# Low-part split of the normalised convolution output moved from GpSimd to the Vector engine, with the semaphores and weight-split loop around it, plus a step increment in the attention transposes

A Trainium2 kernel in raw Bass, reviewed for correctness before it was run.

## The reference

~~~python
import jax
import jax.numpy as jnp
from jax import lax
import numpy as np
D_MODEL = 1024
BATCH = 1
SEQ = 1024
DEPTH = 2
DEC_BATCH = 8
DEC_SEQ = 16
PAST_LEN = 1024
CHUNK = 64
A_HEADS = 8
A_KV_HEADS = 2
A_GROUP = A_HEADS // A_KV_HEADS
HEAD_DIM = 64
A_Q = A_HEADS * HEAD_DIM
A_KV = A_KV_HEADS * HEAD_DIM
WINDOW = 128
WIN_CHUNKS = WINDOW // CHUNK
ROPE_DIM = HEAD_DIM // 4
ROPE_THETA = 500000.0
CONV_CH = D_MODEL // 2
CONV_W = 31
M_HEADS = 4
M_WIDTH = D_MODEL
M_DIM = M_WIDTH // M_HEADS
QK_CONV_W = 4
D_FF = 4 * D_MODEL
EVEN_IN = A_Q + 2 * A_KV + 2 * CONV_CH
EVEN_MIX = A_Q + CONV_CH
ODD_IN = 4 * M_WIDTH + 2 * M_HEADS
N_EVEN = (DEPTH + 1) // 2
N_ODD = DEPTH // 2
EPS = 1e-6
kernel_name = 'hybrid_streaming_swa_conformer_mlstm_step'
def rmsnorm(x, g):
    xf = x.astype(jnp.float32)
    y = xf * lax.rsqrt(jnp.mean(xf * xf, axis=-1, keepdims=True) + EPS)
    return (y * g.astype(jnp.float32)).astype(x.dtype)
def layernorm(x, g, b):
    xf = x.astype(jnp.float32)
    xc = xf - jnp.mean(xf, axis=-1, keepdims=True)
    y = xc * lax.rsqrt(jnp.mean(xc * xc, axis=-1, keepdims=True) + EPS)
    return (y * g.astype(jnp.float32) + b.astype(jnp.float32)).astype(x.dtype)
def partial_rope(x, pos):
    half = ROPE_DIM // 2
    inv = ROPE_THETA ** (-jnp.arange(half, dtype=jnp.float32) / half)
    ang = pos.astype(jnp.float32)[:, None] * inv[None, :]
    cos = jnp.cos(ang)[:, None, :]
    sin = jnp.sin(ang)[:, None, :]
    xr = x[..., :ROPE_DIM].astype(jnp.float32)
    x1, x2 = xr[..., :half], xr[..., half:]
    rot = jnp.concatenate([x1 * cos - x2 * sin, x2 * cos + x1 * sin], axis=-1)
    return jnp.concatenate([rot.astype(x.dtype), x[..., ROPE_DIM:]], axis=-1)
def causal_dwconv(u_ext, w, b):
    out = lax.conv_general_dilated(u_ext, w[:, None, :].astype(u_ext.dtype), window_strides=(1,),
                                   padding='VALID', dimension_numbers=('NWC', 'WIO', 'NWC'),
                                   feature_group_count=u_ext.shape[-1])
    return out + b.astype(out.dtype)
def sink_attention(q, k, v, mask, sink):
    b, nb, lq, _, dh = q.shape
    qg = q.reshape(b, nb, lq, A_KV_HEADS, A_GROUP, dh)
    s = jnp.einsum('bnqhgd,bnkhd->bnhgqk', qg, k, preferred_element_type=jnp.float32) * (HEAD_DIM ** -0.5)
    s = jnp.where(mask[None, :, None, None], s, -jnp.inf)
    sk = sink.astype(jnp.float32).reshape(A_KV_HEADS, A_GROUP, 1, 1)
    mx = jnp.maximum(jnp.max(s, axis=-1, keepdims=True), sk)
    p = jnp.exp(s - mx)
    p = p / (jnp.sum(p, axis=-1, keepdims=True) + jnp.exp(sk - mx))
    o = jnp.einsum('bnhgqk,bnkhd->bnqhgd', p.astype(v.dtype), v)
    return o.reshape(b, nb, lq, A_HEADS, dh)
def swa_prompt(q, k, v, sink):
    b, s_len, h, dh = q.shape
    nc = s_len // CHUNK
    pad = WIN_CHUNKS * CHUNK
    kp = jnp.pad(k, ((0, 0), (pad, 0), (0, 0), (0, 0)))
    vp = jnp.pad(v, ((0, 0), (pad, 0), (0, 0), (0, 0)))
    kb = jnp.concatenate([kp[:, j * CHUNK:j * CHUNK + s_len].reshape(b, nc, CHUNK, A_KV_HEADS, dh)
                          for j in range(WIN_CHUNKS + 1)], axis=2)
    vb = jnp.concatenate([vp[:, j * CHUNK:j * CHUNK + s_len].reshape(b, nc, CHUNK, A_KV_HEADS, dh)
                          for j in range(WIN_CHUNKS + 1)], axis=2)
    n_keys = (WIN_CHUNKS + 1) * CHUNK
    cidx = jnp.arange(nc)[:, None, None]
    kblk = (jnp.arange(n_keys) // CHUNK)[None, None, :]
    mask = jnp.broadcast_to(cidx + kblk - WIN_CHUNKS >= 0, (nc, CHUNK, n_keys))
    o = sink_attention(q.reshape(b, nc, CHUNK, h, dh), kb, vb, mask, sink)
    return o.reshape(b, s_len, h, dh)
def swa_sample(q, k_all, v_all, sink):
    t = q.shape[1]
    mask = jnp.ones((1, t, k_all.shape[1]), dtype=bool)
    return sink_attention(q[:, None], k_all[:, None], v_all[:, None], mask, sink)[:, 0]
def even_mixer(hn, pos, conv_hist, kv_hist, w_in, sink, cw, cb, lng, lnb, w_out):
    bsz, t, _ = hn.shape
    z = hn @ w_in
    q = partial_rope(z[..., :A_Q].reshape(bsz, t, A_HEADS, HEAD_DIM), pos)
    k = partial_rope(z[..., A_Q:A_Q + A_KV].reshape(bsz, t, A_KV_HEADS, HEAD_DIM), pos)
    v = z[..., A_Q + A_KV:A_Q + 2 * A_KV].reshape(bsz, t, A_KV_HEADS, HEAD_DIM)
    glu_a, glu_g = jnp.split(z[..., A_Q + 2 * A_KV:], 2, axis=-1)
    u = glu_a * jax.nn.sigmoid(glu_g)
    if kv_hist is None:
        o = swa_prompt(q, k, v, sink)
        k_all, v_all = k, v
    else:
        k_all = jnp.concatenate([kv_hist[0].astype(k.dtype), k], axis=1)
        v_all = jnp.concatenate([kv_hist[1].astype(v.dtype), v], axis=1)
        o = swa_sample(q, k_all, v_all, sink)
    u_ext = jnp.concatenate([conv_hist.astype(u.dtype), u], axis=1)
    c = jax.nn.silu(layernorm(causal_dwconv(u_ext, cw, cb), lng, lnb))
    y = jnp.concatenate([o.reshape(bsz, t, A_Q), c], axis=-1) @ w_out
    return y, k_all[:, -WINDOW:], v_all[:, -WINDOW:], u_ext[:, -(CONV_W - 1):]
def mlstm_chunk(carry, inp):
    c_st, n_st, m_st = carry
    q, k, v, ig, lf = inp
    length = q.shape[1]
    b = jnp.cumsum(lf, axis=1)
    a = b + m_st[:, None, :]
    dmat = b[:, :, None, :] - b[:, None, :, :] + ig[:, None, :, :]
    causal = jnp.tril(jnp.ones((length, length), dtype=bool))
    dmat = jnp.where(causal[None, :, :, None], dmat, -jnp.inf)
    m_t = jnp.maximum(a, jnp.max(dmat, axis=2))
    w_inter = jnp.exp(a - m_t)
    s = jnp.einsum('bthd,bshd->btsh', q, k) * jnp.exp(dmat - m_t[:, :, None, :])
    num = jnp.einsum('btsh,bshe->bthe', s, v) + w_inter[..., None] * jnp.einsum('bhed,bthd->bthe', c_st, q)
    den = jnp.sum(s, axis=2) + w_inter * jnp.einsum('bhd,bthd->bth', n_st, q)
    h = num / jnp.maximum(jnp.abs(den), jnp.exp(-m_t))[..., None]
    b_end = b[:, -1]
    dec = b_end[:, None, :] - b + ig
    m_new = jnp.maximum(b_end + m_st, jnp.max(dec, axis=1))
    w_s = jnp.exp(dec - m_new[:, None, :])
    w_c = jnp.exp(b_end + m_st - m_new)
    c_new = w_c[..., None, None] * c_st + jnp.einsum('bsh,bshe,bshd->bhed', w_s, v, k)
    n_new = w_c[..., None] * n_st + jnp.einsum('bsh,bshd->bhd', w_s, k)
    return (c_new, n_new, m_new), h
def mlstm_mixer(hn, qk_hist, c0, n0, m0, chunked, w_in, qkc_w, qkc_b, b_i, b_f, norm_g, w_out):
    bsz, t, _ = hn.shape
    z = hn @ w_in
    qk_ext = jnp.concatenate([qk_hist.astype(z.dtype), z[..., :2 * M_WIDTH]], axis=1)
    qk = jax.nn.silu(causal_dwconv(qk_ext, qkc_w, qkc_b)).astype(jnp.float32)
    q = qk[..., :M_WIDTH].reshape(bsz, t, M_HEADS, M_DIM)
    k = qk[..., M_WIDTH:].reshape(bsz, t, M_HEADS, M_DIM) * (M_DIM ** -0.5)
    v = z[..., 2 * M_WIDTH:3 * M_WIDTH].astype(jnp.float32).reshape(bsz, t, M_HEADS, M_DIM)
    o_gate = jax.nn.sigmoid(z[..., 3 * M_WIDTH:4 * M_WIDTH].astype(jnp.float32))
    gates = z[..., 4 * M_WIDTH:].astype(jnp.float32)
    ig = gates[..., :M_HEADS] + b_i.astype(jnp.float32)
    lf = jax.nn.log_sigmoid(gates[..., M_HEADS:] + b_f.astype(jnp.float32))
    carry = (c0.astype(jnp.float32), n0.astype(jnp.float32), m0.astype(jnp.float32))
    if chunked:
        nc = t // CHUNK
        def to_chunks(a):
            return jnp.swapaxes(a.reshape((bsz, nc, CHUNK) + a.shape[2:]), 0, 1)
        carry, h = lax.scan(mlstm_chunk, carry, (to_chunks(q), to_chunks(k), to_chunks(v), to_chunks(ig), to_chunks(lf)))
        h = jnp.swapaxes(h, 0, 1).reshape(bsz, t, M_HEADS, M_DIM)
    else:
        carry, h = mlstm_chunk(carry, (q, k, v, ig, lf))
    h = h * lax.rsqrt(jnp.mean(h * h, axis=-1, keepdims=True) + EPS) * norm_g.astype(jnp.float32).reshape(M_HEADS, M_DIM)
    y = (h.reshape(bsz, t, M_WIDTH) * o_gate).astype(hn.dtype) @ w_out
    return y, qk_ext[:, -(QK_CONV_W - 1):], carry[0], carry[1], carry[2]
def sq_relu_ffn(x, g, w1, w2):
    h = jax.nn.relu(rmsnorm(x, g) @ w1)
    return (h * h) @ w2
def setup_inputs(seed: int = 0) -> dict:
    key = jax.random.key(seed)
    ks = jax.random.split(key, 32)
    def nrm(k, shape, scale):
        return jax.random.normal(k, shape, jnp.float32) * scale
    swa_rows = min(WINDOW, PAST_LEN)
    return {
        'x_prompt': nrm(ks[0], (BATCH, SEQ, D_MODEL), 1.0),
        'x_sample': nrm(ks[1], (DEC_BATCH, DEC_SEQ, D_MODEL), 1.0),
        'cache_swa_k': nrm(ks[2], (N_EVEN, DEC_BATCH, swa_rows, A_KV_HEADS, HEAD_DIM), 1.0),
        'cache_swa_v': nrm(ks[3], (N_EVEN, DEC_BATCH, swa_rows, A_KV_HEADS, HEAD_DIM), 1.0),
        'state_conv': nrm(ks[4], (N_EVEN, DEC_BATCH, CONV_W - 1, CONV_CH), 0.5),
        'state_qk_conv': nrm(ks[5], (N_ODD, DEC_BATCH, QK_CONV_W - 1, 2 * M_WIDTH), 1.0),
        'state_mlstm_C': nrm(ks[6], (N_ODD, DEC_BATCH, M_HEADS, M_DIM, M_DIM), 0.05),
        'state_mlstm_n': nrm(ks[7], (N_ODD, DEC_BATCH, M_HEADS, M_DIM), 0.5),
        'state_mlstm_m': nrm(ks[8], (N_ODD, DEC_BATCH, M_HEADS), 0.5),
        'norm_mix_g': 1.0 + nrm(ks[9], (DEPTH, D_MODEL), 0.02),
        'norm_ffn_g': 1.0 + nrm(ks[10], (DEPTH, D_MODEL), 0.02),
        'norm_out_g': 1.0 + nrm(ks[11], (D_MODEL,), 0.02),
        'w_in_even': nrm(ks[12], (N_EVEN, D_MODEL, EVEN_IN), D_MODEL ** -0.5),
        'attn_sink': nrm(ks[13], (N_EVEN, A_HEADS), 0.5),
        'conv_w': nrm(ks[14], (N_EVEN, CONV_W, CONV_CH), CONV_W ** -0.5),
        'conv_b': nrm(ks[15], (N_EVEN, CONV_CH), 0.02),
        'conv_ln_g': 1.0 + nrm(ks[16], (N_EVEN, CONV_CH), 0.02),
        'conv_ln_b': nrm(ks[17], (N_EVEN, CONV_CH), 0.02),
        'w_out_even': nrm(ks[18], (N_EVEN, EVEN_MIX, D_MODEL), EVEN_MIX ** -0.5),
        'w_in_odd': nrm(ks[19], (N_ODD, D_MODEL, ODD_IN), D_MODEL ** -0.5),
        'qk_conv_w': nrm(ks[20], (N_ODD, QK_CONV_W, 2 * M_WIDTH), QK_CONV_W ** -0.5),
        'qk_conv_b': nrm(ks[21], (N_ODD, 2 * M_WIDTH), 0.02),
        'gate_b_i': nrm(ks[22], (N_ODD, M_HEADS), 0.1),
        'gate_b_f': 3.0 + nrm(ks[23], (N_ODD, M_HEADS), 0.5),
        'mlstm_norm_g': 1.0 + nrm(ks[24], (N_ODD, M_WIDTH), 0.02),
        'w_out_odd': nrm(ks[25], (N_ODD, M_WIDTH, D_MODEL), M_WIDTH ** -0.5),
        'w_ff1': nrm(ks[26], (DEPTH, D_MODEL, D_FF), D_MODEL ** -0.5),
        'w_ff2': nrm(ks[27], (DEPTH, D_FF, D_MODEL), 0.5 * D_FF ** -0.5),
    }
def reference(x_prompt, x_sample, cache_swa_k, cache_swa_v, state_conv, state_qk_conv, state_mlstm_C,
              state_mlstm_n, state_mlstm_m, norm_mix_g, norm_ffn_g, norm_out_g, w_in_even, attn_sink, conv_w,
              conv_b, conv_ln_g, conv_ln_b, w_out_even, w_in_odd, qk_conv_w, qk_conv_b, gate_b_i, gate_b_f,
              mlstm_norm_g, w_out_odd, w_ff1, w_ff2):
    bp, s_len, _ = x_prompt.shape
    bs, t_len, _ = x_sample.shape
    pos_p = jnp.arange(s_len, dtype=jnp.int32)
    pos_s = PAST_LEN + jnp.arange(t_len, dtype=jnp.int32)
    xp, xs = x_prompt, x_sample
    kp_l, vp_l, cvp_l, qkp_l, cp_l, np_l, mp_l = [], [], [], [], [], [], []
    ks_l, vs_l, cvs_l, qks_l, cs_l, ns_l, ms_l = [], [], [], [], [], [], []
    for l in range(DEPTH):
        if l % 2 == 0:
            i = l // 2
            prm = (w_in_even[i], attn_sink[i], conv_w[i], conv_b[i], conv_ln_g[i], conv_ln_b[i], w_out_even[i])
            yp, kp, vp, cvp = even_mixer(rmsnorm(xp, norm_mix_g[l]), pos_p,
                                         jnp.zeros((bp, CONV_W - 1, CONV_CH), xp.dtype), None, *prm)
            ys, ks_, vs_, cvs = even_mixer(rmsnorm(xs, norm_mix_g[l]), pos_s, state_conv[i],
                                           (cache_swa_k[i], cache_swa_v[i]), *prm)
            kp_l.append(kp); vp_l.append(vp); cvp_l.append(cvp)
            ks_l.append(ks_); vs_l.append(vs_); cvs_l.append(cvs)
        else:
            j = l // 2
            prm = (w_in_odd[j], qk_conv_w[j], qk_conv_b[j], gate_b_i[j], gate_b_f[j], mlstm_norm_g[j], w_out_odd[j])
            yp, qkp, cpn, npn, mpn = mlstm_mixer(rmsnorm(xp, norm_mix_g[l]),
                                                 jnp.zeros((bp, QK_CONV_W - 1, 2 * M_WIDTH), xp.dtype),
                                                 jnp.zeros((bp, M_HEADS, M_DIM, M_DIM), jnp.float32),
                                                 jnp.zeros((bp, M_HEADS, M_DIM), jnp.float32),
                                                 jnp.zeros((bp, M_HEADS), jnp.float32), True, *prm)
            ys, qks, csn, nsn, msn = mlstm_mixer(rmsnorm(xs, norm_mix_g[l]), state_qk_conv[j], state_mlstm_C[j],
                                                 state_mlstm_n[j], state_mlstm_m[j], False, *prm)
            qkp_l.append(qkp); cp_l.append(cpn); np_l.append(npn); mp_l.append(mpn)
            qks_l.append(qks); cs_l.append(csn); ns_l.append(nsn); ms_l.append(msn)
        xp = xp + yp
        xs = xs + ys
        xp = xp + sq_relu_ffn(xp, norm_ffn_g[l], w_ff1[l], w_ff2[l])
        xs = xs + sq_relu_ffn(xs, norm_ffn_g[l], w_ff1[l], w_ff2[l])
    y_prompt = rmsnorm(xp, norm_out_g)
    y_sample = rmsnorm(xs, norm_out_g)
    return (y_prompt, y_sample,
            jnp.stack(kp_l), jnp.stack(vp_l), jnp.stack(cvp_l), jnp.stack(qkp_l),
            jnp.stack(cp_l), jnp.stack(np_l), jnp.stack(mp_l),
            jnp.stack(ks_l), jnp.stack(vs_l), jnp.stack(cvs_l), jnp.stack(qks_l),
            jnp.stack(cs_l), jnp.stack(ns_l), jnp.stack(ms_l))
_drawn_inputs = setup_inputs
def setup_inputs(seed=0):
    import zlib
    import numpy as np
    out = dict(_drawn_inputs(seed))
    spreads = {}
    factors = {'norm_ffn_g': 2.893,
     'norm_out_g': 8.011,
     'attn_sink': 35.15,
     'conv_ln_g': 3.264,
     'conv_ln_b': 3.268,
     'mlstm_norm_g': 32.839}
    for name, (base, spread) in spreads.items():
        noise = np.random.default_rng([zlib.crc32(name.encode()), seed]).standard_normal(out[name].shape)
        drawn = base * np.exp(spread * noise) if base else spread * noise
        out[name] = jnp.asarray(drawn.astype(out[name].dtype))
    for name, factor in factors.items():
        out[name] = (out[name] * factor).astype(out[name].dtype)
    return out
~~~

## The kernel before

This version passed the check below.

Parts that the change does not touch are left out, as marked.

~~~python
import concourse.bass as bass
from concourse import mybir
from contextlib import ExitStack
F32 = mybir.dt.float32
F32R = mybir.dt.float32r
ALU = mybir.AluOpType
ACT = mybir.ActivationFunctionType
AX = mybir.AxisListType.X
P = 128
D = 1024
KT = D // P
TP = 1024
NB, TB = 8, 16
T = TP + NB * TB
NT = 3
TN = T // NT
EPS = 1e-6
NEG = -1e30
CH = 64
NCH = TP // CH
HD = 64
WIN = 128
SK = WIN + TB
ATT_SCALE = HD ** -0.5
CW = 31
HIST = CW - 1
CT = 4
SLOT_IN = [2, 4, 3, 5]
T3 = 20
DVE_TAPS = {0: 0, 2: CW, 3: 2 * CW}
POOL_TAPS = [(1, r) for r in range(CW)] + [(3, r) for r in range(T3, CW)]
POOL_STEPS = 2 + 4 * (len(POOL_TAPS) - 1)
EXT = HIST + TP + NB * (HIST + TB)
MH = 4
MD = 256
MA = MD + 1
LC = 128
NLC = TP // LC
QW = 4
QH = QW - 1
QEXT = QH + TP + NB * (QH + TB)
FC = 8
FK = 4
POOL_Y = 2
U_IN0, U_OUT0, U_FF0 = 0, 14, 22
U_GATE = U_FF0 + FC * 8
U_HEAD = U_GATE + 1
U_OUT1 = U_HEAD + MH * 8
U_FF1 = U_OUT1 + 8
N_UNITS = U_FF1 + FC * 8
B_IN0, B_OUT0, B_FF0 = 0, 14, 22
B_GATE = B_FF0 + FC * 12
B_HEAD = B_GATE + 1
B_OUT1 = B_HEAD + MH * 8
B_FF1 = B_OUT1 + 8
B_END = B_FF1 + FC * 12
FF_BLOCKS = [1, 2, 3, 4, 6, 8, 10, 12]
C_G = 0
C_CW = C_G + 5 * KT
C_CB = C_CW + CT * CW
C_LG = C_CB + CT
C_LB = C_LG + CT
C_SINK = C_LB + CT
C_SINKS = C_SINK + 4
C_GB = C_SINKS + 1
C_BSEL = C_GB + 1
C_M0 = C_BSEL + NB
C_POW = C_M0 + NB
C_MH = C_POW + 2
NCOL = C_MH + MH * 16
K_ID, K_ONE, K_PERM, K_CAUS, K_BLK = range(5)
NK = 5
H_W, H_B, H_G, H_SEL = 0, 16, 20, 22
NH = H_SEL + P
NCS = 4
CS_USES = NB // NCS
SEQ = list(range(NLC - 1)) + [NLC, NLC - 1]
STREAMS = [[b] for b in range(NLC - 2)] + [[NLC - 2, NLC - 1], [], []]
PIECE_BANK, STREAM_BANK = 6, 7
PIECES = 6
LAST_O = 2
HT = 288
ONE = 1
NSINK = 2
GATE_TO_EXP, GATE_ROWS = 20, 21
LOW = 6 * EXT + T
HIGH = (NLC + 1) * MA + 2 * QEXT + 2 * NB * P + 2 * MA + NCS * 2 * MA
def build(nc, t):
    es = ExitStack()
    with es:
        def sb(name, shape, dt=F32):
            return es.enter_context(nc.sbuf_tensor(name, shape, dt))
        def sem(name):
            return es.enter_context(nc.semaphore(name))
# ... lines 95 to 101 left out
        with nc.sbuf_tensor("a_lo", [P, KT, T], F32R) as a_lo:
# ... lines 103 to 107 left out
        with nc.sbuf_tensor("h_hi", [P, FK, T], F32R) as h_hi, nc.sbuf_tensor("h_lo", [P, FK, T], F32R) as h_lo:
            pass
        high = sb("high", [P, HIGH])
        psum = es.enter_context(nc.psum_tensor("psum", [P, 8, 512], F32))
# ... lines 112 to 132 left out
        take = carve(low)
        ext = take(CT + 2, EXT)
        vT = take(T)
        take = carve(high)
# ... lines 137 to 181 left out
        mend = take(16)
        ws8 = take(NB)
        sm = take(2, 8)
        wd = take(MH * 16)
        junk = take(MD)
        Q_INT, Q_WS, Q_G, Q_EM = range(4)
        cols_in, mats_in, cs_tab_in, cache_in, hist_in = [sem(n) for n in (
            "cols_in", "mats_in", "cos_sin_in", "cache_in", "hist_in")]
        x_in = [sem(f"x_in{k}") for k in range(KT)]
        w_in = [sem(f"w_in{s}") for s in range(2)]
        split_step, w_high, w_split = sem("split_step"), sem("w_high"), sem("w_split")
        block_done, evicted = sem("block_done"), sem("evicted")
        sq_done, ssq_done = sem("sq_done"), sem("ssq_done")
        aux_done, aux_read, rsum_done, rbc_done = [sem(n) for n in ("aux_done", "aux_read", "rsum_done", "rbc_done")]
        hi_done, lo_done, hsq_done, h_done = [sem(n) for n in ("hi_done", "lo_done", "hsq_done", "h_done")]
        pads, sig_done, ext_done, conv_done, rope_done, kc_done, kv_out = [sem(n) for n in (
            "pads", "sig_done", "ext_done", "conv_done", "rope_done", "kc_done", "kv_out")]
        conv_out = [sem(f"conv_state_out{j}") for j in range(CT)]
        pool_conv, ln_sum, ln_read, ln_rest = [sem(n) for n in ("pool_conv", "ln_sum", "ln_read", "ln_rest")]
        ln_sq, ln_v, ln_rstd, ln_scaled, ln_y, ln_hi, ln_lo = [sem("ln_" + n) for n in (
            "sq", "var", "rstd", "scaled", "y", "hi", "lo")]
        q_staged, s_done, stat_done, m_done, p_done, t_done, pt_done, ptb_done, pe_step, pv_done, den_done, o_done, ot_done, \
            ahi_done, mixed = [sem("att_" + n) for n in (
                "staged", "scores", "stat", "max", "probs", "tr", "tr_copied", "tr_last_copied", "step", "pv", "den", "out", "out_tr",
                "hi", "mixed")]
        spilled, gates_act, gate_rows, g_out = sem("spilled"), sem("gates_act"), sem("gate_rows"), sem("gate_out")
        par_in, head_set, qconv, qsilu, osig, vtr, vcp = [sem("m_" + n) for n in (
            "par_in", "head_set", "conv", "silu", "ogate", "vtr", "vcopied")]
        qh_in = [sem(f"m_hist_in{i}") for i in range(4)]
        qh_out = [sem(f"m_hist_out{i}") for i in range(4)]
        es_done, e_done, st_done, intra_done, kw_done, ab_done, tb_done, num_done, c_done, cu_done, dn_done, ss_done, \
            sc_own, sc_done, hn_done, ht_done, mix_done = [sem("m_" + n) for n in (
                "scores", "decay", "gated", "intra", "kw", "numer", "inter_scaled", "num", "delta", "state", "den",
                "ss", "pow", "scale", "hn", "hT", "mix")]
        cs_in = [sem(f"m_cs_in{s}") for s in range(NCS)]
        cs_out = [sem(f"m_cs_out{s}") for s in range(NCS)]
        qx_done, kwm_done, csc_done, csu_done, cp_out, mix_out = [sem("m_" + n) for n in (
            "qx", "kwm", "sample_delta", "sample_state", "prompt_out", "mix_out")]
        gact_own = sem("gates_act_own")
        vc_in, v_old_out, act_step = sem("cached_values_in"), sem("v_old_out"), sem("act_step")
        piece_done, piece_out = sem("piece_done"), sem("piece_out")
        back_high, back_split = sem("back_high"), sem("back_split")
        mix_back = [sem(f"mix_back{h}") for h in range(MH)]
        y_done, y_pool, y_scaled, y_out = sem("y_done"), sem("y_pool"), sem("y_scaled"), sem("y_out")
        block = es.enter_context(nc.Block())
        AX_R0, AX_KROPE, AX_V, AX_QROPE = 0, 3, 6, 12
        AX_R1 = AX_QROPE + 4 * NT
        AX_R2 = AX_R1 + NT
        AX_GT = AX_R2 + NT
        AX_WC = AX_GT + 3
        AX_R3 = AX_WC + 1
        AX_R4 = AX_R3 + NT
        UNITS = 2 * NCH + NB
# ... lines 235 to 252 left out
        def attention_steps(engine, step):
            for n in range(6):
                step(n // 2, n % 2)
            with engine.Fori(3, NCH) as c:
                step(c, 0)
                step(c, 1)
# ... lines 259 to 265 left out
        def gain(m, k):
            return cols[:, C_G + KT * m + k:C_G + KT * m + k + 1]
        def tok(i):
            return slice(i * TN, (i + 1) * TN)
        def sample(v, pre, width):
            return v.rearrange("p (b w) -> p b w", w=width)[:, :, pre:pre + TB]
        @block.sync
        def _(sp):
# ... lines 274 to 278 left out
            load(1, 1, None)
            with sp.Fori(1, N_UNITS // 2) as i:
                for s in range(2):
                    load(2 * i + s, s, 2 * i + (s - 1))
            load(N_UNITS - 1, 0, N_UNITS - 2)
        @block.gpsimd
        def _(pool):
            def split(s, loads, units, used):
                pool.wait_ge(w_in[s], loads * 16)
                if used is not None:
                    pool.wait_ge(block_done, used)
                pool.sem_inc(split_step, 1)
                nc.gpsimd.tensor_scalar(w_hi[:, s, :], w_raw[:, s, :], 1.0, 1.0, ALU.mult, ALU.mult)\
                    .then_inc(w_high, 1)
                pool.wait_ge(w_high, units)
                nc.gpsimd.tensor_tensor(w_lo[:, s, :], w_raw[:, s, :], w_hi[:, s, :].bitcast(F32), ALU.subtract)\
                    .then_inc(w_split, 1)
            def single(u, used):
                split(u % 2, u // 2 + 1, u + 1, used)
            def ff(u0, b0):
                before = [-1, 0] + FF_BLOCKS[:6]
                with pool.Fori(0, FC) as c:
                    for j in range(8):
                        u = u0 + j
# ... lines 303 to 305 left out
            def tap(n):
                j, r = POOL_TAPS[n]
                src, dst = ext[:, SLOT_IN[j], :], ext[:, j, :]
                sdst = sample(dst[:, TP:T], 0, TB)
                ssrc = src[:, HIST + TP:EXT].rearrange("p (b w) -> p b w", w=HIST + TB)[:, :, r:r + TB]
                w = cols[:, C_CW + CW * j + r:C_CW + CW * j + r + 1]
                if n == 0:
                    pool.wait_ge(cols_in, 16)
                    pool.wait_ge(pads, 1)
                    pool.wait_ge(hist_in, 16 * CT)
                    pool.wait_ge(ext_done, j + 1)
                    cb = cols[:, C_CB + j:C_CB + j + 1]
                    nc.gpsimd.tensor_scalar(dst[:, 0:TP], src[:, 0:TP], w, cb, ALU.mult, ALU.add)\
                        .then_inc(pool_conv, 1)
                    nc.gpsimd.tensor_scalar(sdst, ssrc, w, cb, ALU.mult, ALU.add).then_inc(pool_conv, 1)
                    return
                if n == CW:
                    pool.wait_ge(conv_done, 2 * (DVE_TAPS[3] + T3))
                m = 4 * n - 2
                parts = [(dst[:, 0:TP], src[:, r:r + TP], product_p),
                         (sdst, ssrc, sample(product_s, 0, TB))]
                for q, (_, a, z) in enumerate(parts):
                    pool.wait_ge(pool_conv, m + q - 1)
                    nc.gpsimd.tensor_scalar(z, a, w, 1.0, ALU.mult, ALU.mult).then_inc(pool_conv, 1)
                for q, (o, _, z) in enumerate(parts):
                    pool.wait_ge(pool_conv, m + q + 1)
                    nc.gpsimd.tensor_tensor(o, o, z, ALU.add).then_inc(pool_conv, 1)
            single(0, None)
            single(1, None)
            taps = iter(range(len(POOL_TAPS)))
            for u in range(2, U_OUT0):
                single(u, u - 1)
                for _ in range(2 if u >= 5 else 0):
                    tap(next(taps))
            for n in taps:
                tap(n)
            pool.wait_ge(pool_conv, POOL_STEPS)
            pool.dma_start(vc[:, :, :], t["vcache"]).then_inc(vc_in, 16)
            pool.wait_ge(vc_in, 16)
            pool.dma_start(t["v_old"], vc[TB:WIN, :, :]).then_inc(v_old_out, 16)
            pool.wait_ge(v_old_out, 16)
            for u in (U_OUT0, U_OUT0 + 1):
                single(u, u - 1)
            for i in range(NT - 1):
                pool.wait_ge(ln_hi, i + 1)
                nc.gpsimd.tensor_tensor(a_lo[:, CT:2 * CT, tok(i)], ext[:, 0:CT, tok(i)],
                                        a_hi[:, CT:2 * CT, tok(i)].bitcast(F32), ALU.subtract)\
                    .then_inc(ln_rest, 1)
            with pool.Fori(U_OUT0 // 2 + 1, U_FF0 // 2) as i:
                for s in range(2):
                    split(s, i + 1, 2 * i + (s + 1), 2 * i + (s - 1))
            ff(U_FF0, B_FF0)
            single(U_GATE, B_GATE - 2)
            single(U_HEAD, B_GATE)
            single(U_HEAD + 1, B_GATE + 1)
            pool.wait_ge(cols_in, 16)
            for j in (2, 3):
                single(U_HEAD + j, B_HEAD + j - 1)
            def head(h, last):
                def head_unit(j):
                    u = U_HEAD + j
                    split(u % 2, 4 * h + (u // 2 + 1), 8 * h + (u + 1), 8 * h + (B_HEAD + j - 1))
                for j in range(4, 8):
                    head_unit(j)
                for p in range(NLC + 1):
                    s = p % 2
                    pool.wait_ge(ss_done, 9 * h + (p + 1))
                    nc.gpsimd.tensor_tensor(sm[:, s, 4:5], sm[:, s, 3:4], cols[:, C_POW:C_POW + 1], ALU.add)\
                        .then_inc(sc_own, 1)
                    pool.wait_ge(sc_own, 18 * h + (2 * p + 1))
                    nc.gpsimd.tensor_tensor(sm[:, s, 5:6], sm[:, s, 4:5], cols[:, C_POW + 1:C_POW + 2], ALU.pow)\
                        .then_inc(sc_own, 1)
                    pool.wait_ge(sc_own, 18 * h + (2 * p + 2))
                    nc.gpsimd.tensor_tensor(sm[:, s, 6:7], sm[:, s, 5:6], sm[:, s, 2:3], ALU.mult)\
                        .then_inc(sc_done, 1)
                    if last and p > LAST_O:
                        k = p - LAST_O - 1
                        pool.wait_ge(mix_back[k // 2], 16)
                        nc.gpsimd.tensor_scalar(a_hi[:, k, :], back[:, k, :], 1.0, 1.0, ALU.mult, ALU.mult)\
                            .then_inc(back_high, 1)
                        pool.wait_ge(back_high, k + 1)
                        nc.gpsimd.tensor_tensor(a_lo[:, k, :], back[:, k, :], a_hi[:, k, :].bitcast(F32),
                                                ALU.subtract).then_inc(back_split, 1)
                    if p in (1, 2):
                        head_unit(p + 7)
                    if p in (7, 8) and not last:
                        head_unit(p + 3)
            with pool.Fori(0, MH - 1) as h:
                head(h, False)
            head(MH - 1, True)
            with pool.Fori(0, 3) as i:
                for s in range(2):
                    u = U_OUT1 + 2 + s
                    split(u % 2, i + (u // 2 + 1), 2 * i + (u + 1), 2 * i + (B_OUT1 + s + 1))
            ff(U_FF1, B_FF1)
            pool.wait_ge(rbc_done, 5)
            for k in range(KT - POOL_Y, KT):
                nc.gpsimd.tensor_tensor(x[:, k, :], x[:, k, :], rbc[:, :], ALU.mult).then_inc(y_pool, 1)
        @block.tensor
        def _(pe):
            mm = nc.tensor.matmul
            tr = nc.tensor.transpose
            def passes(s, k, kk, b, hi, lo, first, last):
                z = 3 * (b % 2)
                n = 0
                for w, a in ((w_hi, hi), (w_hi, lo), (w_lo, hi)):
                    for i in range(NT):
                        r = mm(psum[:, z + i, 0:TN], w[:, s, k * P:(k + 1) * P], a[:, kk, tok(i)],
                               start=first and n == 0, stop=last and n == 2)
                    n += 1
# ... lines 416 to 447 left out
            def ff(u0, b0, base, sums):
                unit(u0 % 2, u0 + 1, b0, b0 - 1, split_ready(base, sums))
                def chunk(c):
# ... lines 451 to 453 left out
                    for j in range(4):
                        u = u0 + FK + j
                        pe.wait_ge(w_split, 8 * c + (u + 1))
                        for o in range(2):
# ... lines 458 to 463 left out
                            r.then_inc(block_done, 1)
                with pe.Fori(0, FC - 1) as c:
                    chunk(c)
                    unit(u0 % 2, 8 * c + (u0 + 9), b0, 12 * c + (b0 + 11))
# ... lines 468 to 471 left out
            unit(1, 2, 1, None)
            with pe.Fori(1, 5) as i:
                for s in range(2):
                    unit(s, 2 * i + (s + 1), s, 2 * i + (s - 1))
            def rope(n, b, src):
                pe.wait_ge(evicted, b + 1)
                for i in range(NT):
                    aux(n + i, [(0, TN, (mats[:, K_PERM, :], src[:, tok(i)], True, True))])
            unit(0, 11, 10, 9)
            rope(AX_KROPE, 8, kT)
# ... lines 482 to 503 left out
                    pe.wait_ge(kc_done, 1)
                    for v in range(2):
                        h_ = slice(HD * v, HD * v + HD)
                        r = mm(psum[h_, p, 0:SK], qss[h_, b, :], kc[h_, b, :], start=True, stop=True)
                else:
                    pe.wait_ge(q_staged, n + 2)
                    w = CH * (c + 1) if isinstance(c, int) and c < 2 else 3 * CH
                    for v in range(2):
                        r = mm(psum[:, p, 192 * v:192 * v + w], qs[:, v, 2 * p:2 * p + 2, :],
                               kT[:, bass.ds(CH * c - (w - CH), w)], start=True, stop=True)
                r.then_inc(s_done, 1)
            def flip(c, p):
                n = 2 * c + p
                pe.wait_ge(p_done, n + 1)
                if not first_two(n):
                    pe.wait_ge(pt_done, n - 1)
                if not (isinstance(n, int) and n < 6):
                    pe.wait_ge(ptb_done, min(n - 5, 2 * NCH - 4) if isinstance(n, int) else n - 5)
                if is_sample(c):
                    tr(psum[:, 2 + 2 * p, 0:P], pr[:, p, 0:P], ident)
                    r = tr(psum[0:TB, 2 + 2 * p, P:2 * P], pr[:, p, P:SK], ident)
                else:
                    for v in range(2):
                        for g, w, k0, _ in key_blocks(c):
                            r = tr(psum[0:w, 2 + 2 * p + g, P * v:P * v + P], pr[:, p, 192 * v + k0:192 * v + k0 + w],
                                   ident)
                r.then_inc(t_done, 1)
            def weigh(c, p):
                n = 2 * c + p
                pe.wait_ge(pt_done, n + 1)
                if not (isinstance(c, int) and (c < 2 or c >= NCH)):
                    pe.wait_ge(ptb_done, n - 3)
                if not first_two(n):
                    pe.wait_ge(mixed, n - 1)
                pe.sem_inc(pe_step, 1)
                if is_sample(c):
                    b = n - 2 * NCH
# ... lines 541 to 554 left out
            def layer_norm(n):
                if n == 2 * NCH + 1:
                    pe.wait_ge(conv_done, 2 * (DVE_TAPS[3] + T3))
                    pe.wait_ge(pool_conv, POOL_STEPS)
                    pe.wait_ge(ptb_done, 2 * NCH - 4)
                for g in {1: (0, 1), 3: (2,), 5: (3,), 6: (4,), 7: (5,)}.get(n - 2 * NCH, ()):
                    i = g % NT
                    if g >= 2:
                        pe.wait_ge(ln_read, g - 1)
                    if g >= NT:
                        pe.wait_ge(ln_sq, i + 1)
                    for j in range(CT):
                        r = mm(psum[:, 3 + 2 * (g % 2), 0:TN], ones, ext[:, j, tok(i)] if g < NT else lnsq[:, j, :],
                               start=j == 0, stop=j == CT - 1)
                    r.then_inc(ln_sum, 1)
            def step(c, p):
                for k, stage in ((0, scores), (3, flip_out), (2, weigh), (1, flip)):
                    u = earlier(c, p, k)
                    if u:
                        stage(*u)
                if isinstance(c, int):
                    layer_norm(2 * c + p)
            pe.wait_ge(evicted, B_OUT0)
            pe.wait_ge(aux_read, AX_R1)
            attention_steps(pe, step)
            pe.wait_ge(mixed, 2 * NCH + NB)
            pe.wait_ge(ln_read, 2 * NT)
            def normed_conv(k):
                if k == CT:
                    pe.wait_ge(ln_lo, 1)
                    pe.wait_ge(ln_rest, NT - 1)
            for j in range(2):
                unit(j, U_OUT0 + j + 1, j, B_OUT0 + j - 1, None if j else normed_conv)
            with pe.Fori(1, 4) as i:
                for s in range(2):
                    unit(s, 2 * i + (U_OUT0 + s + 1), s, 2 * i + (B_OUT0 + s - 1))
            ff(U_FF0, B_FF0, KT, (AX_R1, 1))
            unit(0, U_GATE + 1, B_GATE, B_GATE - 1, split_ready(2 * KT, (AX_R2, 2)))
            for j in range(3):
                unit((U_HEAD + j) % 2, U_HEAD + j + 1, B_HEAD + j, B_HEAD + j - 1)
            pe.wait_ge(gates_act, 4)
            for g in range(3):
                aux(AX_GT + g, [(P, P * i, P * i + P, rows[:, P * (4 * g + i):P * (4 * g + i + 1)])
                                for i in range(min(4, NLC + 1 - 4 * g))])
            pe.wait_ge(gate_rows, GATE_ROWS)
            aux(AX_WC, [(0, MH * 16, (ones[0:MH, :], wd[0:MH, :], True, True))])
            pe.wait_ge(aux_read, AX_R3)
            def head(h, last):
                def turn(n, src):
                    if n >= 2:
                        pe.wait_ge(vcp, 10 * h + (n - 1))
                    for j in range(2):
                        r = tr(psum[:, 6 + n % 2, P * j:P * j + P], src(j), ident)
                    r.then_inc(vtr, 1)
                for j in range(2, 6):
# ... lines 610 to 623 left out
                def piece(m):
# ... lines 625 to 634 left out
                    for k in range(KT):
                        for q, (w, a) in enumerate(((w_hi, a_hi), (w_hi, a_lo), (w_lo, a_hi))):
                            r = mm(psum[:, PIECE_BANK, 0:TN], w[:, s, k * P:(k + 1) * P], a[:, k, tok(i)],
                                   start=k == 0 and q == 0, stop=k == KT - 1 and q == 2)
                    r.then_inc(piece_done if i < 2 else block_done, 1)
# ... lines 640 to 717 left out
                if not last:
# ... lines 719 to 721 left out
                    unit((U_HEAD + 2) % 2, 8 * h + (U_HEAD + 11), b, 8 * h + (b - 1))
            with pe.Fori(0, MH - 1) as h:
                head(h, False)
            head(MH - 1, True)
            pe.wait_ge(mix_done, 9 * MH + ONE)
            pe.wait_ge(csu_done, 8 * MH + ONE)
            def heads_split(k):
                if k < KT - 2:
                    pe.wait_ge(back_split, k + 1)
                else:
                    pe.wait_ge(lo_done, 3 * KT + (k - KT + 3))
            for j in range(8):
                u, b = U_OUT1 + j, B_OUT1 + j
                unit(u % 2, u + 1, b, b - 1, heads_split if j == 0 else None)
            ff(U_FF1, B_FF1, 3 * KT + 2, (AX_R3, 3))
            token_sums(AX_R4, 4)
        @block.vector
        def _(dve):
            V = nc.vector
            for counted in [h_done, mix_done, csu_done, mix_out, cp_out] + cs_out + qh_out:
                dve.sem_inc(counted, ONE)
            def rest(m, k, n, src=None, g=None):
                dve.wait_ge(hi_done, n)
                src = x[:, k, :] if src is None else src
                V.scalar_tensor_tensor(out=a_lo[:, k, :], in0=src, scalar=1.0 if m is None else gain(m, k),
                                       in1=a_hi[:, k, :].bitcast(F32), op0=ALU.mult, op1=ALU.subtract)\
                    .then_inc(lo_done, 1)
            def add_squares(m, k):
                n = KT * m + k
                dve.wait_ge(sq_done, n + 1)
                q = (sq, hid)[k % 2]
                if k == 0:
                    V.tensor_copy(ssq[:, :], q).then_inc(ssq_done, 1)
                else:
                    dve.wait_ge(ssq_done, n)
                    V.tensor_tensor(ssq[:, :], ssq[:, :], q, ALU.add).then_inc(ssq_done, 1)
            def token_scale(n, m):
                for i in range(NT):
                    dve.wait_ge(aux_done, n + i + 1)
                    V.tensor_scalar(rbc[:, tok(i)], psum[:, 6 + (n + i) % 2, 0:TN], 1.0 / D, EPS, ALU.mult, ALU.add)\
                        .then_inc(aux_read, 1)
                dve.wait_ge(aux_read, n + NT)
# ... lines 764 to 773 left out
            def ff(b0, m, last):
                hb = FK * FC * (b0 > B_GATE)
                def up(c, j):
# ... lines 777 to 780 left out
                    dve.wait_ge(hsq_done, FK * c + (hb + j + 1))
                    V.tensor_tensor(h_lo[:, j, :], hid, h_hi[:, j, :].bitcast(F32), ALU.subtract).then_inc(h_done, 1)
                with dve.Fori(0, FC - 1) as c:
                    for j in range(FK):
                        up(c, j)
# ... lines 786 to 789 left out
                for k in range(KT):
                    residual(b0 + FK + k, 12 * (FC - 1) + (b0 + FK + k + 1), k)
                    if not last:
                        rest(m, k, (m if m < 3 else m + 1) * KT + k + 1)
                    add_squares(m, k)
            dve.wait_ge(cols_in, 16)
            dve.wait_ge(mats_in, 16)
            for k in range(KT):
                rest(0, k, k + 1)
                add_squares(0, k)
            V.memset(ext[:, 2:CT + 2, 0:HIST], 0.0).then_inc(pads, 1)
            token_scale(AX_R0, 0)
            def glu(j):
                project(2 * j, za)
                project(2 * j + 1, zs)
                dve.wait_ge(sig_done, j + 1)
                e = ext[:, SLOT_IN[j], :]
                V.tensor_tensor(e[:, HIST:HIST + TP], za[:, 0:TP], zs[:, 0:TP], ALU.mult)
                V.tensor_tensor(sample(e[:, HIST + TP:EXT], HIST, HIST + TB), sample(za[:, TP:T], 0, TB),
                                sample(zs[:, TP:T], 0, TB), ALU.mult).then_inc(ext_done, 1)
            def conv(j, first, last):
                src, dst = ext[:, SLOT_IN[j], :], ext[:, j, :]
                sdst = sample(dst[:, TP:T], 0, TB)
                ssrc = src[:, HIST + TP:EXT].rearrange("p (b w) -> p b w", w=HIST + TB)
                n = 2 * DVE_TAPS[j]
                if first == 0:
# ... lines 816 to 820 left out
                    if j > 0:
                        dve.wait_ge(conv_done, n)
                        dve.wait_ge(conv_out[SLOT_IN.index(j)], 32)
                    V.tensor_scalar(dst[:, 0:TP], src[:, 0:TP], w, cb, ALU.mult, ALU.add).then_inc(conv_done, 1)
                    V.tensor_scalar(sdst, ssrc[:, :, 0:TB], w, cb, ALU.mult, ALU.add).then_inc(conv_done, 1)
                    first = 1
# ... lines 827 to 834 left out
            def rope(n, dst, tile):
                for i in range(NT):
                    dve.wait_ge(aux_done, n + i + 1)
                    V.tensor_tensor(za[:, tok(i)], psum[:, 6 + (n + i) % 2, 0:TN], sin[:, tok(i)], ALU.mult)\
                        .then_inc(aux_read, 1)
                    V.tensor_tensor(dst[:, tok(i)], dst[:, tok(i)], cos[:, tok(i)], ALU.mult).then_inc(rope_done, 1)
                    dve.wait_ge(aux_read, n + i + 1)
                    dve.wait_ge(rope_done, 2 * (NT * tile + i) + 1)
                    V.tensor_tensor(dst[:, tok(i)], dst[:, tok(i)], za[:, tok(i)], ALU.add).then_inc(rope_done, 1)
            glu(0)
            conv(0, 0, 13)
# ... lines 846 to 878 left out
            def centre(i):
                dve.wait_ge(ln_sum, i + 1)
                for j in range(CT):
                    r = V.scalar_tensor_tensor(out=ext[:, j, tok(i)], in0=psum[:, 3 + 2 * (i % 2), 0:TN],
                                               scalar=-1.0 / (CT * P), in1=ext[:, j, tok(i)],
                                               op0=ALU.mult, op1=ALU.add)
                r.then_inc(ln_read, 1)
            def variance(i):
                n = NT + i
                dve.wait_ge(ln_sum, n + 1)
                V.tensor_scalar(rows_v[:, tok(i)], psum[:, 3 + 2 * (n % 2), 0:TN], 1.0 / (CT * P), EPS,
                                ALU.mult, ALU.add).then_inc(ln_read, 1)
                dve.wait_ge(ln_read, n + 1)
                V.reciprocal(rows_v[:, tok(i)], rows_v[:, tok(i)]).then_inc(ln_v, 1)
            def scaled(i):
                dve.wait_ge(ln_rstd, i + 1)
                V.tensor_tensor(ext[:, 0:CT, tok(i)], ext[:, 0:CT, tok(i)],
                                rows_v[:, tok(i)].unsqueeze(1).to_broadcast([P, CT, TN]), ALU.mult)\
                    .then_inc(ln_scaled, 1)
            def conv_split(i):
                dve.wait_ge(ln_y, CT * (i + 1))
                V.tensor_scalar(a_hi[:, CT:2 * CT, tok(i)], ext[:, 0:CT, tok(i)], 1.0, None, ALU.mult)\
                    .then_inc(ln_hi, 1)
                if i < NT - 1:
                    return
                dve.wait_ge(ln_hi, i + 1)
                V.tensor_tensor(a_lo[:, CT:2 * CT, tok(i)], ext[:, 0:CT, tok(i)],
                                a_hi[:, CT:2 * CT, tok(i)].bitcast(F32), ALU.subtract).then_inc(ln_lo, 1)
            def stage(c, p):
                n = 2 * c + p
                if not first_two(n):
                    dve.wait_ge(s_done, n - 1)
                for v in range(2):
                    h_ = slice(HD * v, HD * v + HD)
                    r = V.tensor_scalar(qs[h_, v, 2 * p:2 * p + 2, :], qT[h_, 2 * p:2 * p + 2, bass.ds(CH * c, CH)],
                                        1.0, None, ALU.mult)
                r.then_inc(q_staged, 1)
            def maxima(c, p):
                n = 2 * c + p
                width, col = (1, 4) if is_sample(c) else (2, 2 * p)
                if is_sample(c):
                    src = psum[:, p, 0:SK].unsqueeze(1)
                else:
                    w = CH * (c + 1) if isinstance(c, int) and c < 2 else 3 * CH
                    src = psum[:, p, 0:384].rearrange("p (v k) -> p v k", v=2)[:, :, 0:w]
                dve.wait_ge(s_done, n + 1)
                if not first_two(n):
                    dve.wait_ge(p_done, n - 1)
                V.tensor_reduce(st[:, p, 0:width], src, AX, ALU.max).then_inc(stat_done, 1)
                dve.wait_ge(stat_done, n + (NSINK + 1))
                V.scalar_tensor_tensor(out=st[:, p, 2:2 + width], in0=st[:, p, 0:width], scalar=-ATT_SCALE,
# ... lines 930 to 954 left out
            def mixed_in(c, p):
                n = 2 * c + p
                places = result_places(c, p)
                dve.wait_ge(ahi_done, n + 1)
                for h_, k, at, src in places:
                    r = V.tensor_tensor(a_lo[h_, k, at], src, a_hi[h_, k, at].bitcast(F32), ALU.subtract)
                r.then_inc(mixed, 1)
            def copy_last(c, p):
# ... lines 963 to 1214 left out
        def _(act):
            A = nc.scalar.activation
            dma = act.dma_start
            def high_part(m, k, src=None):
                src = x[:, k, :] if src is None else src
                A(a_hi[:, k, :], src, ACT.Copy, scale=1.0 if m is None else gain(m, k)).then_inc(hi_done, 1)
            def square(m, k):
                n = KT * m + k
# ... lines 1223 to 1308 left out
            def result_high(c, p):
                n = 2 * c + p
                act.wait_ge(ot_done, n + 1)
                act.sem_inc(act_step, 1)
                for h_, k, at, src in result_places(c, p):
                    r = A(a_hi[h_, k, at], src, ACT.Copy)
                r.then_inc(ahi_done, 1)
            def step(c, p):
# ... lines 1317 to 1320 left out
                i = 2 * c + p - 2 * NCH - 4 if isinstance(c, int) else -1
                if 0 <= i < NT:
                    if i == 0:
                        for j in (1, 3):
                            act.wait_ge(conv_out[j], 32)
                    act.wait_ge(ln_read, i + 1)
                    if i > 0:
                        act.wait_ge(ln_sum, NT + i)
                    A(lnsq[:, :, :], ext[:, 0:CT, tok(i)], ACT.Square).then_inc(ln_sq, 1)
            attention_steps(act, step)
            for i in range(NT):
                act.wait_ge(ln_v, i + 1)
                A(zs[:, tok(i)], zs[:, tok(i)], ACT.Sqrt).then_inc(ln_rstd, 1)
            for i in range(NT):
                act.wait_ge(ln_scaled, i + 1)
                for j in range(CT):
                    A(ext[:, j, tok(i)], ext[:, j, tok(i)], ACT.Silu, bias=cols[:, C_LB + j:C_LB + j + 1],
                      scale=cols[:, C_LG + j:C_LG + j + 1]).then_inc(ln_y, 1)
            act.wait_ge(ln_lo, 1)
            act.wait_ge(ln_rest, NT - 1)
            act.wait_ge(kv_out, 16 * 4)
            for j in range(CT):
                act.wait_ge(conv_out[j], 32)
            for k in range(KT):
                dma(x[:, k, :], t["x"][k]).then_inc(x_in[k], 16)
            for k in range(KT - 1):
                act.wait_ge(evicted, B_OUT0 + k + 1)
                square(1, k)
            act.wait_ge(block_done, B_OUT0 + KT)
            for k in range(KT):
                if k == KT - 1:
                    act.wait_ge(evicted, B_OUT0 + KT)
                high_part(1, k)
            square(1, KT - 1)
            root(1)
            ff(B_FF0, 2, False)
            root(2)
            act.wait_ge(gate_rows, 5)
# ... lines 1359 to 1371 left out
            def head(h, last):
# ... lines 1373 to 1440 left out
                def ogate(m):
                    if m < 2:
                        act.wait_ge(piece_out, PIECES * h + (m + 1))
                    else:
                        act.wait_ge(evicted, 8 * h + (B_HEAD + 8))
                    A(mo[:, 1, tok(m)], mo[:, 1, tok(m)], ACT.Sigmoid).then_inc(osig, 1)
                decay(0)
                keys(0)
# ... lines 1449 to 1512 left out
F = "float32"
_OUTS = {
# ... lines 1515 to 1519 left out
def _lay_out(i):
# ... lines 1521 to 1581 left out
    pos = np.concatenate([np.arange(TP), np.tile(1024 + np.arange(TB), NB)]).astype(np.float32)
# ... lines 1583 to 1635 left out
def kernel(**inputs):
# ... lines 1637 to 1642 left out
    for name, a in arrays.items():
        t[name] = nc.dram_tensor("in_" + name, a.shape, F32, kind="ExternalInput").ap()
    for name, shape in _OUTS.items():
        t[name] = nc.dram_tensor("out_" + name, shape, F32, kind="ExternalOutput").ap()
# ... lines 1647 to 1650 left out
~~~

## The change

The layer-normed convolution output is split into a high and a low float32r part before the even layer's output projection. This version lets the Vector engine compute all three token thirds of the low part, so GpSimd only splits weights there and the `ln_rest` semaphore disappears. The GpSimd weight splits for the output projection become one uniform loop. The attention transposes on the Tensor engine get the same step increment after their waits that the weighting stage already has, and an unused parameter of `rest` goes.

~~~diff
--- before.py
+++ after.py
@@ -196,9 +196,9 @@
         hi_done, lo_done, hsq_done, h_done = [sem(n) for n in ("hi_done", "lo_done", "hsq_done", "h_done")]
         pads, sig_done, ext_done, conv_done, rope_done, kc_done, kv_out = [sem(n) for n in (
             "pads", "sig_done", "ext_done", "conv_done", "rope_done", "kc_done", "kv_out")]
         conv_out = [sem(f"conv_state_out{j}") for j in range(CT)]
-        pool_conv, ln_sum, ln_read, ln_rest = [sem(n) for n in ("pool_conv", "ln_sum", "ln_read", "ln_rest")]
+        pool_conv, ln_sum, ln_read = sem("pool_conv"), sem("ln_sum"), sem("ln_read")
         ln_sq, ln_v, ln_rstd, ln_scaled, ln_y, ln_hi, ln_lo = [sem("ln_" + n) for n in (
             "sq", "var", "rstd", "scaled", "y", "hi", "lo")]
         q_staged, s_done, stat_done, m_done, p_done, t_done, pt_done, ptb_done, pe_step, pv_done, den_done, o_done, ot_done, \
             ahi_done, mixed = [sem("att_" + n) for n in (
@@ -343,16 +343,9 @@
             pool.dma_start(vc[:, :, :], t["vcache"]).then_inc(vc_in, 16)
             pool.wait_ge(vc_in, 16)
             pool.dma_start(t["v_old"], vc[TB:WIN, :, :]).then_inc(v_old_out, 16)
             pool.wait_ge(v_old_out, 16)
-            for u in (U_OUT0, U_OUT0 + 1):
-                single(u, u - 1)
-            for i in range(NT - 1):
-                pool.wait_ge(ln_hi, i + 1)
-                nc.gpsimd.tensor_tensor(a_lo[:, CT:2 * CT, tok(i)], ext[:, 0:CT, tok(i)],
-                                        a_hi[:, CT:2 * CT, tok(i)].bitcast(F32), ALU.subtract)\
-                    .then_inc(ln_rest, 1)
-            with pool.Fori(U_OUT0 // 2 + 1, U_FF0 // 2) as i:
+            with pool.Fori(U_OUT0 // 2, U_FF0 // 2) as i:
                 for s in range(2):
                     split(s, i + 1, 2 * i + (s + 1), 2 * i + (s - 1))
             ff(U_FF0, B_FF0)
             single(U_GATE, B_GATE - 2)
@@ -518,8 +511,9 @@
                 if not first_two(n):
                     pe.wait_ge(pt_done, n - 1)
                 if not (isinstance(n, int) and n < 6):
                     pe.wait_ge(ptb_done, min(n - 5, 2 * NCH - 4) if isinstance(n, int) else n - 5)
+                pe.sem_inc(pe_step, 1)
                 if is_sample(c):
                     tr(psum[:, 2 + 2 * p, 0:P], pr[:, p, 0:P], ident)
                     r = tr(psum[0:TB, 2 + 2 * p, P:2 * P], pr[:, p, P:SK], ident)
                 else:
@@ -580,10 +574,9 @@
             pe.wait_ge(mixed, 2 * NCH + NB)
             pe.wait_ge(ln_read, 2 * NT)
             def normed_conv(k):
                 if k == CT:
-                    pe.wait_ge(ln_lo, 1)
-                    pe.wait_ge(ln_rest, NT - 1)
+                    pe.wait_ge(ln_lo, NT)
             for j in range(2):
                 unit(j, U_OUT0 + j + 1, j, B_OUT0 + j - 1, None if j else normed_conv)
             with pe.Fori(1, 4) as i:
                 for s in range(2):
@@ -739,9 +732,9 @@
         def _(dve):
             V = nc.vector
             for counted in [h_done, mix_done, csu_done, mix_out, cp_out] + cs_out + qh_out:
                 dve.sem_inc(counted, ONE)
-            def rest(m, k, n, src=None, g=None):
+            def rest(m, k, n, src=None):
                 dve.wait_ge(hi_done, n)
                 src = x[:, k, :] if src is None else src
                 V.scalar_tensor_tensor(out=a_lo[:, k, :], in0=src, scalar=1.0 if m is None else gain(m, k),
                                        in1=a_hi[:, k, :].bitcast(F32), op0=ALU.mult, op1=ALU.subtract)\
@@ -898,10 +891,8 @@
             def conv_split(i):
                 dve.wait_ge(ln_y, CT * (i + 1))
                 V.tensor_scalar(a_hi[:, CT:2 * CT, tok(i)], ext[:, 0:CT, tok(i)], 1.0, None, ALU.mult)\
                     .then_inc(ln_hi, 1)
-                if i < NT - 1:
-                    return
                 dve.wait_ge(ln_hi, i + 1)
                 V.tensor_tensor(a_lo[:, CT:2 * CT, tok(i)], ext[:, 0:CT, tok(i)],
                                 a_hi[:, CT:2 * CT, tok(i)].bitcast(F32), ALU.subtract).then_inc(ln_lo, 1)
             def stage(c, p):
@@ -1335,10 +1326,9 @@
                 act.wait_ge(ln_scaled, i + 1)
                 for j in range(CT):
                     A(ext[:, j, tok(i)], ext[:, j, tok(i)], ACT.Silu, bias=cols[:, C_LB + j:C_LB + j + 1],
                       scale=cols[:, C_LG + j:C_LG + j + 1]).then_inc(ln_y, 1)
-            act.wait_ge(ln_lo, 1)
-            act.wait_ge(ln_rest, NT - 1)
+            act.wait_ge(ln_lo, NT)
             act.wait_ge(kv_out, 16 * 4)
             for j in range(CT):
                 act.wait_ge(conv_out[j], 32)
             for k in range(KT):
~~~

## The check

The check is the build for the chip, then a run in the instruction-level simulator with its race detector on. The run must end, and the outputs must be finite and agree with the reference within bounds. The ways it can end:

A. it passes
B. a data race: two accesses to the same memory (SBUF, PSUM or DRAM) that nothing orders, a PSUM bank conflict among them
C. a semaphore race: a wait that different increments can meet, or an increment or clear that is not ordered with a wait and can change what the wait sees
D. deadlock or hang: instructions wait on each other for ever, whether the build finds the cycle, the simulator stops, or the run times out
E. NaN or inf turns up in an output or on the way
F. wrong values: finite, but they differ from the reference by more than the check allows
G. a read of memory that was never written or still holds another tile's data, or an access out of bounds
H. the build refuses the kernel: no space, an operand or instruction that the hardware rules do not allow, or a check of the builder such as low-precision accumulation
I. the chip stops the program with an error

## The review, before the run

**GpSimd loop bounds.** The two `single` calls and `Fori(8, 11)` become `Fori(7, 11)`.
- At i=7, s=0 the call is `split(0, 8, 15, 13)`. The old `single(14, 13)` gave slot 0, 14//2+1 = 8 loads, 15 units and used 13.
- At i=7, s=1 it is `split(1, 8, 16, 14)`, the same as `single(15, 14)`.
- The last trip, i=10, ends at unit 21, just before `U_FF0` = 22.
- Without the `ln_hi` waits GpSimd can run earlier, but unit 16 still waits for `block_done` >= 15, so no weight slot is overwritten while in use.

**`ln_lo` counts.** `conv_split` now increments `ln_lo` once for each i in 0..2, three in all, from one engine in order. The Tensor and Scalar engines both wait for `NT` = 3. No visible line still names `ln_rest`.

**`a_lo[:, CT:2*CT]`.** The Vector engine writes each third after `dve.wait_ge(ln_hi, i + 1)`, which covers its own `a_hi` write. The Tensor engine reads channels from `CT` up only after `normed_conv` has waited at `k == CT` of the first output unit. Later units follow in its program order. The earlier readers are the input projections. Writing the matching part of `a_hi` on the Vector engine already needed the same ordering, and the old i=2 case wrote `a_lo` from that engine.

**`ext` against the reload of `x`.** The region sizes suggest that `x` lies over `low`, which holds `ext` and `vT`. The Scalar engine issues `dma(x[:, k, :], t["x"][k])` only after `ln_lo` = 3, so all three reads of `ext` have finished. GpSimd's convolution reads and writes are ordered by a longer path: `pool_conv` to the Tensor engine's `layer_norm`, then `ln_sum`, the Vector engine's `centre`, and so on to `ln_lo`. The `kv_out` and `conv_out` waits remain.

**Ordering lost with `ln_rest`.** This place deserves the least trust. `ln_rest` also told the Scalar engine that GpSimd was past `pool.wait_ge(v_old_out, 16)`, so the outgoing DMA that reads `vc` had finished.
- `LOW = 6 * EXT + T` is filled exactly by `ext` and `vT`, so `vc` should not lie under `x`.
- If `vc` lies in `high`, its later writers come after output-projection evictions. The Tensor engine needs the split of unit 14 for those, and GpSimd makes that split after `v_old_out`. The edge therefore survives through `w_split`, `block_done` and `evicted`.
- If 1024 words of `vc` lay inside the upper half of `a_lo`, they could not fit in the 768 words of the first two thirds of a row. They would have met the old Vector engine write of the last third too.

**`pe_step`.** `flip` runs 2·16+8 = 40 times, so this adds 40 increments. No visible line waits on `pe_step`, and `weigh` increments it in the same way inside the same loop. The increment follows the existing waits and orders nothing new.

**Deadlock.** The new Vector engine wait is on its own earlier `ln_hi` increment. GpSimd loses a wait and no engine gains a wait on another engine that could close a cycle.

**Numerics and legality.** The operation, operands, dtypes and three-dimensional shape are those already used for the last third. The subtraction takes both inputs from SBUF over the full 128 partitions, so the quadrant hazard that the Trainium skill's "VectorE: DVE Perf Modes" describes does not arise.

**PSUM.** No bank or accumulation group changes, and the transposes keep `p_done`, `pt_done` and `ptb_done`.

**Signature of `rest`.** `g` was never read in the body, and visible calls pass at most `src`. A hidden call with `g=` would fail at build, but it would have had no purpose.

Chances: A 0.90, B 0.04, C 0.015, D 0.015, E 0.003, F 0.007, G 0.005, H 0.012, I 0.003.

Forecast: A

## The result

The version passed the check.

## Which parts matter

Each of these was run through the same check:

- the change without its part at lines 200 to 200 (from `pool_conv, ln_sum, ln_read, ln_rest = [sem(n) for n in ("pool_conv", "`) of the kernel before: passed the check

## Why

The version passes because the producer of two thirds of the low part changed engine, and every count that depended on that producer changed with it. Apart from the result itself, one further run is shown: the change without its part at line 200 also passed. That run keeps `ln_rest` declared although none of the printed code uses it any more, so the declaration carries no weight. It tests none of the waits.

**Low part in `a_lo[:, CT:2*CT]`.** Before, the Vector engine made the last third and GpSimd the first two. `conv_split` now has no early return for `i < NT - 1`, so `.then_inc(ln_lo, 1)` fires for i = 0, 1 and 2, which makes three.
- The Tensor engine waits with `pe.wait_ge(ln_lo, NT)`, also three, inside the first output unit at `k == CT`.
- Had the early return stayed, `ln_lo` would have stopped at 1 and the Tensor engine would have waited for ever.
- Had the wait stayed at 1, the Tensor engine could have read thirds that were not yet written.

**`a_hi` read back on the engine that wrote it.** `dve.wait_ge(ln_hi, i + 1)` stands between the write of third i and the subtraction that reads it. `ln_hi` rises once per call, so the threshold names exactly that write. Moving this wait below the subtraction would have left a read after write on one engine with nothing to order it.

**Reuse of `ext`.** The Scalar engine starts `dma(x[:, k, :], t["x"][k])` after `act.wait_ge(ln_lo, NT)`. If `x` lies over `ext`, as the region sizes suggest, the third `ln_lo` increment shows that all three subtractions have read their part. A wait of 1 there would have allowed the reload under the last two reads. The carving lines are left out, so the overlap itself is not confirmed.

**GpSimd weight splits.** `pool.Fori(U_OUT0 // 2, U_FF0 // 2)` runs i = 7 to 10.
- At i = 7 it gives `split(0, 8, 15, 13)` and `split(1, 8, 16, 14)`, the same arguments as the removed `single(14, 13)` and `single(15, 14)`.
- At i = 8, s = 0, unit 16 takes slot 0 again after `block_done` reaches 15, when block 14 is finished with that slot.
- A start of 8 would have skipped units 14 and 15, and the first output unit would have lacked its weights.

**Possible cycle.** In code order the Tensor engine reaches the first output unit and waits there for the split weights and for `ln_lo`. GpSimd splits units 14 and 15 on block counts 13 and 14, both reached earlier. The Vector engine's low part waits on `ln_y` and its own `ln_hi`. On GpSimd, unit 16 is the first split that waits for the first output block, so none of the waits above depends on that block.

**The edge that `ln_rest` also carried.** GpSimd used to signal it after `pool.wait_ge(v_old_out, 16)`. GpSimd still makes the split of unit 14 after that wait, so work that follows the first output block keeps the edge. The Scalar engine's reload of `x` comes before that and no longer gets the edge from `ln_rest`. The pass shows that no conflict arose. Where `vc` lies is not printed, so which path or placement protects it is not settled.

**`pe_step` in `flip`.** The increment adds 40, one for each of 2·16 + 8 steps. No printed line waits on it. The kernel before has no such line in `flip` and also passed. What the line does for the schedule or the race detector is not shown, and no variant of the change without it was run.

## On a chip

A simulator pass leaves open whether the Vector engine's subtraction gives the same bits on silicon as GpSimd's did; nothing shown settles that. `pe.sem_inc(pe_step, 1)` stands apart from any transpose. The Trainium skill's page "PSUM — Partial Sum Buffer" says that an increment on a sequencer-only instruction does not signal completion, so it would be unsafe to start waiting on `pe_step` as if it did, should it issue that way.

## The review in hindsight

The forecast was right. Two steps decided it: the count "`ln_lo` once for each i in 0..2, three in all, from one engine in order", set against both waits for `NT`, and the working out of `split(0, 8, 15, 13)` and `split(1, 8, 16, 14)` against the removed calls.

The section on ordering lost with `ln_rest` was the right place to dwell on, because a removed semaphore can carry more than its name says. The GpSimd end of its chain, the unit 14 split after the `v_old_out` wait, is printed; the body of `unit`, the evictions and the later writers of `high` are left out, so the rest of the chain is inferred.

The side argument there is weaker. "If 1024 words of `vc` lay inside the upper half of `a_lo`" takes a size and a place for `vc` from lines that are left out. It was put as a condition and the forecast did not need it.

## What to carry to other kernels

When work moves from one engine to another, recount each semaphore over all trips and change every wait on it together, the wait that guards reuse of the source buffer included. When a semaphore disappears, list what else its producer had already waited for, and find another path that still carries each such edge on which later accesses to the same memory depend. When separate calls are folded into a loop, evaluate the loop's arguments at its first and last trip against the calls they replace.
